# A change to a kernel

A Trainium2 kernel in raw Bass. Each change is traced through the code before it is run; then its result is given, and at the end why.

## The inputs

From the reference program:

~~~python
D_MODEL = 1024
BATCH = 1
SEQ = 128
DEPTH = 2
DEC_BATCH = 1
DEC_SEQ = 128
PAST_LEN = 128
GRID_W = 64
HEAD_DIM = 64
A_HEADS = 6
A_KV_HEADS = 2
A_GROUP = A_HEADS // A_KV_HEADS
WINDOW = 128
B_HEADS = 4
B_DK = 64
B_DV = 64
CHUNK = 64
F_BIAS = 3.0
C_HEADS = 6
C_Q_RANK = 256
C_KV_RANK = 128
C_NOPE = 64
C_ROPE = 32
C_QK = C_NOPE + C_ROPE
C_V = 64
A_Q = A_HEADS * HEAD_DIM
A_KV = A_KV_HEADS * HEAD_DIM
B_QK = B_HEADS * B_DK
B_V = B_HEADS * B_DV
C_OUT = C_HEADS * C_V
D_MIX = A_Q + B_V + C_OUT
IN_SIZES = (A_Q, A_KV, A_KV, B_QK, B_QK, B_V, B_V, 4 * B_HEADS, C_Q_RANK, C_KV_RANK, C_ROPE)
IN_SPLITS = tuple(sum(IN_SIZES[:i + 1]) for i in range(len(IN_SIZES) - 1))
D_IN = sum(IN_SIZES)
D_FF = 2816
N_EXPERTS = 8
TOP_K = 2
D_FF_EXPERT = 3584
N_DENSE = (DEPTH + 1) // 2
N_MOE = DEPTH // 2
Q_BLOCK = 128
ROPE_THETA = 10000.0
EPS = 1e-6
NEG_INF = -1e30
kernel_name = 'hybrid_diffusion_swa_mlstm_mla_step'
~~~

The reference program's inputs, by name, type and shape:

~~~text
x_prompt: float32 [1, 128, 1024]
x_sample: float32 [1, 128, 1024]
c: float32 [1, 1024]
cache_swa_k: float32 [1, 2, 128, 2, 64]
cache_swa_v: float32 [1, 2, 128, 2, 64]
cache_mla_ckv: float32 [1, 2, 128, 128]
cache_mla_krope: float32 [1, 2, 128, 32]
state_mlstm_C: float32 [1, 2, 2, 4, 64, 64]
state_mlstm_n: float32 [1, 2, 2, 4, 64]
state_mlstm_m: float32 [1, 2, 2, 4]
c_ctx: float32 [1024]
ada_w: float32 [2, 1024, 6144]
ada_b: float32 [2, 6144]
norm1_g: float32 [2, 1024]
norm2_g: float32 [2, 1024]
w_in: float32 [2, 1024, 2096]
a_qn_g: float32 [2, 64]
a_kn_g: float32 [2, 64]
a_sink: float32 [2, 6]
b_gate_b: float32 [2, 16]
b_hn_g: float32 [2, 64]
c_qa_g: float32 [2, 256]
c_kva_g: float32 [2, 128]
c_wuq: float32 [2, 256, 576]
c_wukv: float32 [2, 128, 768]
c_qn_g: float32 [2, 96]
c_kn_g: float32 [2, 96]
w_out: float32 [2, 1024, 1024]
ffn_w1: float32 [1, 1024, 2816]
ffn_w3: float32 [1, 1024, 2816]
ffn_w2: float32 [1, 2816, 1024]
moe_router: float32 [1, 1024, 8]
moe_w1: float32 [1, 8, 1024, 3584]
moe_w3: float32 [1, 8, 1024, 3584]
moe_w2: float32 [1, 8, 3584, 1024]
~~~

## The kernel

This version passes the check below. Parts that the changes do not touch are left out, as marked.

~~~python
import concourse.bass as bass
from concourse import mybir
from contextlib import ExitStack
import numpy as np
D = 1024
TOK = 128
DEPTH = 2
KD = D // 128
HD = 64
A_H, A_KV, A_G = 6, 2, 3
B_H = 4
C_H, C_NOPE, C_ROPE, C_V = 6, 64, 32, 64
# ... lines 13 to 16 left out
D_FF, N_EXP, D_FFE = 2816, 8, 3584
# ... lines 18 to 83 left out
def build_program(nc, I, O):
    f32, i32, u32, f32r = mybir.dt.float32, mybir.dt.int32, mybir.dt.uint32, mybir.dt.float32r
    ALU, ACT, AX = mybir.AluOpType, mybir.ActivationFunctionType, mybir.AxisListType
    ctx = ExitStack()
    with ctx:
        def sb(name, shape, dt=f32):
            return ctx.enter_context(nc.sbuf_tensor(name, shape, dt))
        def sem(name):
            return ctx.enter_context(nc.semaphore(name))
        ring = sb("ring", [128, N_SLOT, SLOT])
        x = sb("x", [128, 2, D])
        xr = sb("xr", [128, 2, D])
        xnT = sb("xnT", [128, 2, KD, TOK])
# ... lines 97 to 108 left out
        modT = sb("modT", [128, 4, KD, 2])
        modS = sb("modS", [128, 2, KD, 2])
        cT32 = sb("cT32", [128, KD, 32])
        ngT = sb("ngT", [128, 4 * KD])
        router = sb("router", [128, KD, N_EXP])
# ... lines 114 to 120 left out
        bias = sb("bias", [128, 2, 512])
# ... lines 122 to 127 left out
        MOD = nc.dram_tensor("gate_rows", (DEPTH, 2, 2, 2 * D), f32).ap()
        PS = ctx.enter_context(nc.psum_tensor("PS", [128, 8, 512], f32))
# ... lines 130 to 137 left out
        def bank(b, n=512, parts=128, a=0):
            return PS[0:parts, b, a:a + n]
        def banks(b, n, parts=128):
            return PS[0:parts, :, :].rearrange("p b n -> p (b n)")[:, b * 512:b * 512 + n]
        ident = K("ident")
        def to_all(column):
            return column.broadcast_to([column.shape[0], 128])
        ones = to_all(K("s_le_t")[:, 127:128])
# ... lines 146 to 148 left out
        xn_flat = xnT[:, :, :, :].rearrange("p s k t -> p (s k t)")
        hid_e = xn_flat[:, 0:FE]
        hid = [xn_flat[:, 0:512], xn_flat[:, 512:1024]]
        y_e = xn_flat[:, 1024:2048]
# ... lines 153 to 158 stand in the diff
        n_done = zeros[:, 0:1]
        row_x = sb("row_x", [128, 2, 2], i32)
        row_y = sb("row_y", [128, 2, 2], i32)
        XY = nc.dram_tensor("expert_rows", (2 * N_EXP + 1, 128, D), f32).ap()
        def num_(s):
            return xr[:, s, 0:520]
        def sig_(s):
            return xr[:, s, 520:776]
# ... lines 167 to 188 left out
        xe_hi = parts[:, 6 * SLOT:6 * SLOT + 1024].rearrange("p (k t) -> p k t", k=KD)
        xe_lo = parts[:, 6 * SLOT + 1024:7 * SLOT].rearrange("p (k t) -> p k t", k=KD)
        t_hi = parts[:, 7 * SLOT:7 * SLOT + FE]
        t_lo = parts[:, 7 * SLOT + FE:8 * SLOT]
        cols = {}
        at = 0
        for name, w in (("var", 18), ("rs", 18), ("tmp", 18), ("bits", 18), ("mx", 6), ("nm", 6), ("ls", 6), ("es", 6), ("sq", 6),
# ... lines 196 to 202 stand in the diff
        MFB = sb("MFB", [8, 3, 128])
        def c_(s, name, n=None):
            a, w = cols[name]
            return SM(s, a, n or w)
# ... lines 207 to 326 left out
        for f in range(N_FE):
            expert_order += [(kind, f, i) for kind in ("w1", "w3") for i in range(PIECES[f])]
            if f:
                expert_order += [("w2", f - 1, i) for i in range(PIECES[f - 1])]
        expert_order += [("w2", N_FE - 1, i) for i in range(PIECES[N_FE - 1])]
# ... lines 332 to 335 left out
        slot_full = [sem(f"slot_full{i}") for i in range(N_SLOT)]
        slot_used = sem("slot_used")
        hi_ready = sem("hi_ready")
        split_done = sem("split_done")
        first_in, x_in = sem("first_in"), sem("x_in")
        small_in = [sem(f"small_in{l}") for l in range(DEPTH)]
# ... lines 342 to 348 stand in the diff
        setup_T, c_ready, ng_ready, zeros_ready = sem("setup_T"), sem("c_ready"), sem("ng_ready"), sem("zeros_ready")
        names = ["modrow_ready", "turned", "mod_ready", "turned_out", "rows_h", "turned_h", "out_h", "mod_h",
                 "ssq_ready", "xr_ready", "xr_T", "xnT_a", "xnT_d", "x_done",
                 "h_ready",
                 "qkA_ready", "TA", "TA_ready", "SA", "nmA", "PA", "PTA", "PTA_a", "PTA_d", "OA", "oA",
                 "cn_ready", "TC", "TC_ready", "C_mm", "C_heads", "C_headsx", "C_sq", "qkC_ready", "TC1", "TC1_a",
                 "TC1_d", "TC2", "TC2_a", "SC", "nmC", "PC", "PTC", "PTC_a", "PTC_d", "OC", "oC",
                 "absf_ready", "log_ready", "lf_ready", "bc_T", "u_ready", "qkB_T", "uT_S", "run_ready", "M_mm",
# ... lines 357 to 363 stand in the diff
        Q = {n: sem(n) for n in names}
        def summed(eng, n, it=None):
# ... lines 366 to 368 left out
        def _(sp):
            for n, (_, pieces) in enumerate(loads):
# ... lines 371 to 373 left out
                elif m >= 0:
# ... lines 375 to 393 left out
            sp.wait_ge(Q["pass_ready"], 1)
# ... lines 395 to 397 left out
            for s, name in ((0, "y_prompt"), (1, "y_sample")):
                sp.wait_ge(Q["x_done"], 7 + s)
                sp.dma_start(O[name][0], x[:, s, :]).then_inc(y_out, 16)
            sp.wait_ge(y_out, 32)
# ... lines 402 to 407 left out
        def _(pool):
# ... lines 409 to 436 left out
            for l in range(DEPTH):
# ... lines 438 to 453 left out
                if l:
                    pool.wait_ge(Q["x_done"], 4)
                for j in range(2):
                    g = 3 * l + 1 + j
                    pool.wait_ge(Q["modrow_ready"], g + 1)
                    for s in range(2):
                        pool.dma_start(MOD[l, j, s, :].rearrange("(j c) -> j c", j=4), modrow[s:128:32, g % 2, :]).then_inc(mod_put, 16)
# ... lines 461 to 471 stand in the diff
                    pool.indirect_dma_start(XY.rearrange("b p c -> (b p) c"),
                                            bass.IndirectOffsetOnAxis(row_x[:, s, j:j + 1].bitcast(u32), 0),
                                            xr[:, s, :], None).then_inc(xe_put, 16)
            pool.wait_ge(xe_put, 16 * 4)
            pool.wait_ge(Q["pass_ready"], 1)
            last = pool.value_load(n_pass[0:1, 1:2], min_val=N_EXP - 1, max_val=2 * N_EXP - 1)
            with pool.Fori(0, last) as it:
                pool.wait_ge(Q["gather_mm"], it * 2 + 2)
                pool.dma_start(xr[:, 0, :], XY[bass.ds(it + 1, 1), :, :].rearrange("b p c -> p (b c)")).then_inc(xe_in, 16)
# ... lines 481 to 493 left out
        def _(pe):
            mm, tr = nc.tensor.matmul, nc.tensor.transpose
            def wait(name, v):
                pe.wait_ge(Q[name], v)
# ... lines 498 to 508 left out
            def T(out, src):
                k = src.shape[0]
                return tr(out, src, ident[0:k, 0:k])
            pe.wait_ge(first_in, 16 * N_FIRST)
            T(bank(0, 2 * KD), crow[:, :])
            T(bank(1, 4 * KD), ngrow[:, :]).then_inc(setup_T, 1)
# ... lines 515 to 582 left out
            def norm_T(l, j, s):
                wait("xr_ready", 4 * l + 2 * j + s + 1)
                for k in range(KD):
                    last = T(bank(4 * s + k // 4, 128, a=128 * (k % 4)), xr[:, s, 128 * k:128 * k + 128])
                last.then_inc(Q["xr_T"], 1)
            def norm_done(l, j, s):
                wait("xnT_a", 4 * l + 2 * j + s + 1)
                wait("xnT_d", 4 * l + 2 * j + s + 1)
# ... lines 591 to 603 left out
            def scores_softmax_out(l, s, X, qT, kT, v, n_kt):
# ... lines 605 to 611 left out
                last.then_inc(Q["S" + X], 1)
                yield
                wait("P" + X, u + 1)
# ... lines 615 to 617 left out
                last.then_inc(Q["PT" + X], 1)
                yield
                wait("PT" + X + "_a", u + 1)
                wait("PT" + X + "_d", u + 1)
# ... lines 622 to 627 left out
                last.then_inc(Q["O" + X], 1)
# ... lines 629 to 659 left out
            def group_B(l, s):
# ... lines 661 to 693 left out
                if s == 0:
# ... lines 695 to 698 left out
                    mm(out[:, :, 4:8], to_all(ident[:, 0:1]), m16[:, :, 4:8], start=True, stop=True).then_inc(Q["last_mm"], 1)
# ... lines 700 to 778 left out
            def out_proj(l, s):
# ... lines 780 to 782 left out
                last.then_inc(Q["o_T"], 1)
# ... lines 784 to 805 left out
            def dense_ffn():
# ... lines 807 to 841 left out
                norm_T(0, 1, 1)
# ... lines 843 to 851 left out
                    if f < N_FF - 1:
                        down(f - 1)
                down(N_FF - 2, (0,))
# ... lines 855 to 880 stand in the diff
                                last = mm(bank(2 + half, 128, a=128 * k), xr[:, s, a:a + 128], P[:, s, :],
                                          start=(s == 0), stop=(s == 1))
                        last.then_inc(Q["gather_mm"], 1)
                def take():
                    for half in range(2):
                        for k in range(4):
# ... lines 887 to 895 stand in the diff
                def expert(it, final):
                    def wait_it(name, per, v):
# ... lines 898 to 902 left out
                    def up(kind, f):
# ... lines 904 to 906 left out
                        per = KD // PIECES[f]
                        for i in range(PIECES[f]):
                            if f == 0 and kind == "w1" and i in (0, PIECES[0] // 2):
# ... lines 910 to 973 left out
            for l in range(DEPTH):
# ... lines 975 to 983 left out
                for i in range(10 if l else 0):
                    next(in0)
                    if i == 3:
                        norm_T(l, 0, 1)
# ... lines 988 to 993 left out
                norm_T(l, 1, 0)
                next(out1)
                next(out1)
# ... lines 997 to 1005 stand in the diff
        def _(act):
            A = nc.scalar.activation
            chain = [0]
            def wait(name, v):
                act.wait_ge(Q[name], v)
            def link(ins):
                chain[0] += 1
                ins.then_inc(act_chain, 1)
                act.wait_ge(act_chain, chain[0])
            for dst, src, s in ((crow[0:KD, :], I["c_ctx"].rearrange("(k p) -> k p", p=128), first_in),
                                (crow[KD:2 * KD, :], I["c"].rearrange("a (k p) -> (a k) p", p=128), first_in),
                                (cst[:, :], I["consts"], first_in),
                                (ngrow[0:2 * KD, :], I["norm1_g"].rearrange("l (k p) -> (l k) p", p=128), first_in),
                                (ngrow[2 * KD:4 * KD, :], I["norm2_g"].rearrange("l (k p) -> (l k) p", p=128), first_in),
                                (x[:, 0, :], I["x_prompt"][0], x_in), (x[:, 1, :], I["x_sample"][0], x_in)):
# ... lines 1021 to 1035 left out
            def c_parts():
                act.wait_ge(setup_T, 1)
                act.wait_ge(zeros_ready, 3)
                A(cT32[:, :, 0:2], bank(0, 2 * KD).rearrange("p (s k) -> p k s", s=2), ACT.Silu).then_inc(c_ready, 1)
            def split_hi(n):
                act.wait_ge(slot_full[n % N_SLOT], full_at[n])
                act.wait_ge(slot_used, hi_after[n] + 1)
                A(hi_part[n], slot(n), ACT.Copy).then_inc(hi_ready, 1)
# ... lines 1044 to 1060 left out
            def norm(l, j, s):
                nu = 4 * l + 2 * j + s
                if nu >= 2:
# ... lines 1064 to 1070 stand in the diff
                if nu < 2:
                    wait("mod_h", 1)
                else:
                    wait("mod_ready", 2 * l + j + 1)
                for k in range(4):
                    last = A(xnT[:, s, k, :], bank(4 * s, 128, a=128 * k), ACT.Identity,
                             scale=modS[:, j, k, s:s + 1], bias=modT[:, 2 * j, k, s:s + 1])
                last.then_inc(Q["xnT_a"], 1)
                if nu in (2, 3):
                    wait("xnT_a", nu + 1)
                    wait("o_T", 2)
                    act.wait_ge(out_sem[0], 16 * 4)
                    act.wait_ge(state_out[0], 16 * 3)
                    A(a_hi[:, 0:4, 128 * s:128 * s + 128], xnT[:, s, 0:4, :], ACT.Copy).then_inc(Q["xs_hi"], 1)
            def in_proj(l, s):
                for n in range(5):
# ... lines 1087 to 1089 left out
                    A(h[:, s, c0:c1], bank(in_bank(l, s, n), c1 - c0), ACT.Copy).then_inc(Q["h_ready"], 1)
                    yield
            def softmax(l, s, X, scale, n_kt):
                u = 2 * l + s
                wait("nm" + X, u + 1)
                p = R(s, SQ, 6 * n_kt * 128)
                w = 128 * n_kt
                for hi in range(6):
                    last = A(p[:, w * hi:w * hi + w], banks(4 * s + hi // 3 * 2, 3 * w)[:, w * (hi % 3):w * (hi % 3) + w], ACT.Exp,
                             bias=c_(s, "nm")[:, hi:hi + 1],
                             scale=scale if X == "A" else c_(s, "sq")[:, hi:hi + 1], accum_out=c_(s, "ls")[:, hi:hi + 1])
                if X == "A":
                    last = A(c_(s, "es"), c_(s, "es"), ACT.Exp)
                last.then_inc(Q["P" + X], 1)
                yield
                wait("PT" + X, u + 1)
                n = 512 * n_kt
                A(R(s, QK, n), banks(4 * s, n), ACT.Copy).then_inc(Q["PT" + X + "_a"], 1)
                yield
                yield
            def group_A(l, s):
# ... lines 1111 to 1113 left out
                A(R(s, QKT, n), banks(4 * s, n), ACT.Copy).then_inc(Q["TA_ready"], 1)
                yield
                yield from softmax(l, s, "A", HD ** -0.5, 1 + s)
            def gates_B(l, s):
# ... lines 1118 to 1120 left out
                A(expl, expl, ACT.Ln, bias=1.0).then_inc(Q["log_ready"], 1)
            def group_B(l, s):
                u = 2 * l + s
                wait("bc_T", u + 1)
                A(R(s, QKT, 512), bank(4 * s + 1), ACT.Copy).then_inc(Q["qkB_T"], 1)
# ... lines 1126 to 1132 left out
                A(sig_(s), h[:, s, BO:BO + 256], ACT.Exp, scale=-1.0).then_inc(Q["E_ready"], 1)
# ... lines 1134 to 1138 left out
                if s == 0:
# ... lines 1140 to 1142 left out
                    A(st[:, 260:520], bank(0, 260, 64), ACT.Copy).then_inc(Q["state_copied"], 1)
                yield
            def group_C(l, s):
# ... lines 1146 to 1148 left out
                A(R(s, QKT, 384 + 128 * s), bank(b0 + 3, 384 + 128 * s), ACT.Copy).then_inc(Q["TC_ready"], 1)
# ... lines 1150 to 1175 left out
                A(R(s, SQ, nh * 96), R(s, QK, nh * 96), ACT.Square).then_inc(Q["C_sq"], 1)
# ... lines 1177 to 1182 left out
                if s == 1:
                    wait("TC2", l + 1)
                    A(R(s, QKT + 2048, 256, 96), bank(b0, 256, 96), ACT.Copy, scale=gcol[:, l, 1:2]).then_inc(Q["TC2_a"], 1)
                yield from softmax(l, s, "C", C_QK ** -0.5, 1 + s)
            def out_proj(l, s):
                wait("o_T", 2 * l + s + 1)
                A(oT(s)[:, 0:512], bank(4 * s), ACT.Copy).then_inc(Q["oT_a"], 1)
# ... lines 1190 to 1204 left out
            def dense_ffn():
                act.wait_ge(zeros_ready, 4)
                for f in range(N_FF):
                    for b in range(3 * f, min(3 * f + 3, 2 * N_EXP + 1)):
                        act.dma_start(XY[b].rearrange("p (a c) -> p a c", a=8),
                                      zeros[:, :].unsqueeze(1).broadcast_to([128, 8, 128])).then_inc(zero_put, 16)
# ... lines 1211 to 1218 left out
                    split_hi(first["w2", f])
                    for s in range(2):
                        wait("hid_T", 2 * f + s + 1)
                        if f >= 2:
                            summed(act, first["w2", f - 2])
                        A(ft_hi[:, s, 256 * (f % 2):256 * (f % 2) + 256], bank(2 * (f % 2) + s, 256), ACT.Copy)\
                            .then_inc(Q["hT_hi"], 1)
                    if f + 2 < N_FF:
                        split_hi(first["up", f + 2, 0])
            def routing():
# ... lines 1229 to 1238 stand in the diff
                if not first:
                    act.wait_ge(slot_used, it * PER_EXPERT + (n - N_HI + 1))
                A(w_hi(j), slot(n), ACT.Copy).then_inc(hi_ready, 1)
            def expert_x(it):
                for half in range(2):
                    act.wait_ge(Q["gather_mm"], it * 2 + (half + 1))
                    A(xe_hi[:, 4 * half:4 * half + 4, :].rearrange("p k t -> p (k t)"), bank(2 + half), ACT.Copy)\
                        .then_inc(Q["xe_hi"], 1)
            def experts():
                act.wait_ge(Q["pass_ready"], 1)
                last = act.value_load(n_pass[0:1, 1:2], min_val=N_EXP - 1, max_val=2 * N_EXP - 1)
                expert_x(0)
                act.wait_ge(Q["zeroed"], 1)
                def expert(it, final):
                    def wait_it(name, per, v):
                        act.wait_ge(Q[name], it * per + v)
                    def turned(f):
# ... lines 1256 to 1258 left out
                        A(t_hi[:, 0:WIDE[f]], banks(6, WIDE[f]), ACT.Copy).then_inc(Q["e_hT_hi"], 1)
                    def silu(f):
# ... lines 1261 to 1263 left out
                        A(hid_e[:, 0:WIDE[f]], banks(0, WIDE[f]), ACT.Silu).then_inc(Q["e_silu"], 1)
                    for j, (kind, f, i) in list(enumerate(expert_order))[AHEAD:]:
# ... lines 1266 to 1268 left out
                        if j == AHEAD + 2:
                            act.wait_ge(slot_used, it * PER_EXPERT + W0)
                            act.wait_ge(y_put, it * 16 + 16)
                            A(y_e[:, 0:512], bank(4), ACT.Copy).then_inc(Q["y_a"], 1)
                        if final and j == AHEAD + 8:
                            act.wait_ge(y_put, last * 16 + 32)
                            A(n_done, ident[:, 0:1], ACT.Copy).then_inc(Q["y_all"], 1)
# ... lines 1276 to 1292 left out
                A(hotT, bank(2, 256), ACT.Copy).then_inc(Q["hotT_ready"], 1)
            modulation()
            ada = chunks(EARLY)
            for l in range(DEPTH):
# ... lines 1297 to 1308 left out
                if l == 1:
                    for i in range(KD + 1):
# ... lines 1311 to 1320 left out
                    expert_hi(0, 0, True)
                norm_out(l, 1, 0)
                if l == 0:
# ... lines 1324 to 1337 stand in the diff
        @block.vector
        def _(dve):
            v = nc.vector
            TT, TS, STT, RED = v.tensor_tensor, v.tensor_scalar, v.scalar_tensor_tensor, v.tensor_reduce
            chain = [0]
            def wait(name, n):
                dve.wait_ge(Q[name], n)
            def link(ins):
                chain[0] += 1
                ins.then_inc(dve_chain, 1)
                dve.wait_ge(dve_chain, chain[0])
# ... lines 1349 to 1369 left out
            v.memset(bias[:, :, :], 0.0).then_inc(zeros_ready, 1)
            v.memset(zeros[:, :], 0.0).then_inc(zeros_ready, 1)
            def gains():
                dve.wait_ge(setup_T, 1)
                v.tensor_copy(ngT[:, :], bank(1, 4 * KD)).then_inc(ng_ready, 1)
# ... lines 1375 to 1380 left out
            def rows_out(g):
                summed(dve, first["ada", g, KD - 1])
                dve.wait_ge(adab_in[g % 2], 32 * (g // 2 + 1) + (32 if g % 2 == 0 else 0))
                if g >= 2:
                    wait("turned", g - 1)
                    if (g - 2) % 3:
                        dve.wait_ge(gate_in, 32 * gates_by(g - 2))
                TT(modrow[:, g % 2, :], bank(ada_banks(g)[0]), bias[:, g % 2, :], ALU.add).then_inc(Q["modrow_ready"], 1)
            def first_out(half):
# ... lines 1390 to 1392 left out
                TT(modrow[:, 0, r], bank(6, 256), bias[:, 0, r], ALU.add).then_inc(Q["modrow_ready" if half else "rows_h"], 1)
# ... lines 1394 to 1401 left out
                STT(modS[:, 0, k, :], modT[:, 1, k, :], 1.0, gains_0, ALU.add, ALU.mult)\
                    .then_inc(Q["mod_ready" if half else "mod_h"], 1)
            def gates_by(g):
                return 2 * (g // 3) + g % 3
            def columns_out(g):
# ... lines 1407 to 1413 left out
                if i != 1:
# ... lines 1415 to 1417 left out
                    STT(modS[:, j, :, :], modT[:, 2 * j + 1, :, :], 1.0, gains_l, ALU.add, ALU.mult).then_inc(Q["mod_ready"], 1)
            def chunks(g):
                while True:
                    for _ in range(KD - 1):
# ... lines 1422 to 1433 left out
            def norm(l, j, s):
                nu = 4 * l + 2 * j + s
# ... lines 1436 to 1442 stand in the diff
                wait("mod_ready", 2 * l + j + 1)
                for k in range(4, KD):
                    last = TS(xnT[:, s, k, :], bank(4 * s + 1, 128, a=128 * (k - 4)),
                              modS[:, j, k, s:s + 1], modT[:, 2 * j, k, s:s + 1], ALU.mult, ALU.add)
                last.then_inc(Q["xnT_d"], 1)
                if nu in (2, 3):
                    wait("xnT_d", nu + 1)
                    wait("o_T", 2)
                    wait("xs_hi", s + 1)
                    t = slice(128 * s, 128 * s + 128)
                    link(v.tensor_copy(a_hi[:, 4:8, t], xnT[:, s, 4:8, :]))
                    TT(a_lo[:, :, t], xnT[:, s, :, :], a_hi[:, :, t].bitcast(f32), ALU.subtract).then_inc(Q["xs_ready"], 1)
            def rope(x_, out, cos, sin, n, half, tmp):
                x1, x2 = x_[:, :, 0:half], x_[:, :, half:2 * half]
                c = cos.unsqueeze(1).broadcast_to([128, n, half])
# ... lines 1458 to 1464 left out
            def softmax(l, s, X, scale, n_kt):
                u = 2 * l + s
                w = 128 * n_kt
                wait("S" + X, u + 1)
# ... lines 1469 to 1471 left out
                if X == "A":
# ... lines 1473 to 1475 left out
                    TS(c_(s, "nm"), c_(s, "mx"), -1.0, None, ALU.mult).then_inc(Q["nm" + X], 1)
                else:
                    STT(c_(s, "nm"), c_(s, "mx"), -1.0, c_(s, "sq"), ALU.mult, ALU.mult).then_inc(Q["nm" + X], 1)
                yield
                wait("P" + X, u + 1)
# ... lines 1481 to 1483 left out
                wait("PT" + X, u + 1)
                n, all_ = 512 * n_kt, 768 * n_kt
                v.tensor_copy(R(s, QK + n, all_ - n), banks(4 * s, all_)[:, n:all_]).then_inc(Q["PT" + X + "_d"], 1)
                yield
                wait("O" + X, u + 1)
                a = 0 if X == "A" else 640
                TT(o[:, s, a:a + 384].rearrange("p (h d) -> p h d", d=HD), bank(4 * s + 3, 384).rearrange("p (h d) -> p h d", d=HD),
                   c_(s, "rinv").unsqueeze(2).broadcast_to([128, 6, HD]), ALU.mult).then_inc(Q["o" + X], 1)
# ... lines 1492 to 1524 left out
            def gates_B(l, s):
                wait("h_ready", 10 * l + 5 * s + 4)
                link(TT(c_(s, "g16"), h[:, s, BG:BG + 16], G(l, "b_gate_b"), ALU.add))
                STT(two(s, "absf"), gates_of(s, 1), -1.0, gates_of(s, 1), ALU.mult, ALU.max).then_inc(Q["absf_ready"], 1)
# ... lines 1529 to 1532 left out
            def log_gates_B(l, s):
                wait("log_ready", 2 * l + s + 1)
                STT(two(s, "lf"), gates_of(s, 1), 0.0, two(s, "expl"), ALU.min, ALU.subtract).then_inc(Q["lf_ready"], 1)
# ... lines 1536 to 1639 left out
            def group_C(l, s):
# ... lines 1641 to 1659 left out
                TS(c_(s, "sq"), r[:, 0:6], C_QK ** -0.5, None, ALU.mult)
# ... lines 1661 to 1663 left out
                last = TS(R(s, QKT + 1024, 512, 96), banks(4 * s, n, 96)[:, 1024:1536], gcol[:, l, 2 * s + 1:2 * s + 2], None, ALU.mult)
                if s == 1:
                    last = TS(R(s, QKT + 1536, 512, 96), banks(4 * s, n, 96)[:, 1536:2048], gcol[:, l, 1:2], None, ALU.mult)
# ... lines 1667 to 1669 left out
            def residual(l, j, s, n, src, tmp):
                xs = x[:, s, 512 * n:512 * n + 512]
                link(TT(tmp, src, gate[:, s, j, 512 * n:512 * n + 512], ALU.mult))
                last = TT(xs, xs, tmp, ALU.add)
# ... lines 1674 to 1679 stand in the diff
                wait("o_T", 2 * l + s + 1)
                v.tensor_copy(oT(s)[:, 512:1024], bank(4 * s + 1)).then_inc(Q["oT_d"], 1)
                yield
                for _ in range(4):
                    yield
            def residuals(l, s):
                for n in range(2):
                    if n == 0:
                        dve.wait_ge(gate_in, 32 * gates_by(3 * l + 1))
# ... lines 1689 to 1706 left out
            def dense_ffn():
                for f in range(N_FF):
# ... lines 1709 to 1723 left out
                    if f + 1 < N_FF:
                        split_lo(first["w2", f])
                for s in range(2):
                    if s == 0:
                        wait("down_mm", 1)
                    else:
                        summed(dve, first["w2", N_FF - 1])
                    for n in range(2):
                        if s == 0 and n == 0:
                            dve.wait_ge(gate_in, 32 * gates_by(2))
                        residual(0, 1, s, n, bank(4 + 2 * s + n), hid[0])
            def routing():
                def two(name, n):
# ... lines 1737 to 1745 stand in the diff
                for s in range(2):
                    last = v.max_index(c_(s, "i8").bitcast(u32), c_(s, "v8"), c_(s, "lg"))
                v8 = two("v8", 2)
                TT(two("e2", 1), v8[:, :, 1:2], v8[:, :, 0:1], ALU.subtract).then_inc(Q["gap_ready"], 1)
                wait("gap_ready", 1)
                link(v.tensor_copy(two("if", 2), two("i8", 2).bitcast(u32)))
                iota8 = K("iota8").unsqueeze(1).broadcast_to([128, 2, N_EXP])
                i1, i2 = two("if", 1), two("if", 2)[:, :, 1:2]
                TT(two("eq", 8), iota8, i2.broadcast_to([128, 2, N_EXP]), ALU.is_equal)
                link(TT(two("sel", 8), iota8, i1.broadcast_to([128, 2, N_EXP]), ALU.is_equal))
                wait("gap_exp", 1)
                link(TS(two("w1", 1), two("e2", 1), 1.0, None, ALU.add))
# ... lines 1758 to 1779 stand in the diff
                    dve.wait_ge(slot_used, it * PER_EXPERT + (W0 + j - 3 + 1))
                TT(w_lo(j, 3), slot(W0 + j), w_hi(j).bitcast(f32), ALU.subtract).then_inc(split_done, 1)
            def expert_x(it):
                for half in range(2):
                    dve.wait_ge(Q["xe_hi"], it * 2 + (half + 1))
                    k = slice(4 * half, 4 * half + 4)
                    TT(xe_lo[:, k, :].rearrange("p k t -> p (k t)"), bank(2 + half),
                       xe_hi[:, k, :].rearrange("p k t -> p (k t)").bitcast(f32), ALU.subtract).then_inc(Q["xe_ready"], 1)
            def experts():
                posm, pj, rj, gap = [small[:, :, cols[n][0]:cols[n][0] + cols[n][1]] for n in ("posm", "pj", "rj", "gap")]
                one, both = [small[:, :, cols[n][0]:cols[n][0] + 8] for n in ("eq", "sel")]
# ... lines 1791 to 1793 left out
                RED(pj[:, :, 0], both, AX.X, ALU.add)
                link(RED(pj[:, :, 1], one, AX.X, ALU.add))
                link(TT(pj[:, :, 0], pj[:, :, 0], pj[:, :, 1], ALU.subtract))
                TS(gap, pj, TOK - 0.5, float(N_EXP * TOK - TOK), ALU.is_gt, ALU.mult)
# ... lines 1798 to 1804 stand in the diff
                last = dve.value_load(n_pass[0:1, 1:2], min_val=N_EXP - 1, max_val=2 * N_EXP - 1)
                expert_x(0)
                def last_rows():
                    link(TS(c_(0, "ssq"), c_(0, "cnt"), float(N_EXP * TOK), -float(TOK), ALU.mult, ALU.add))
                    link(TS(pj, rj, c_(0, "ssq"), None, ALU.subtract))
                    link(TS(gap, pj, -0.5, None, ALU.is_lt))
                    link(STT(rj, rj, float(TOK), gap, ALU.add, ALU.mult))
                    v.tensor_copy(row_y[:, :, :], rj).then_inc(Q["rows_y"], 1)
                def last_sum(i):
                    s = i // 4
                    ys, zs = got[s]
                    if i % 4 == 0:
                        dve.wait_ge(gate_in, 32 * gates_by(5))
# ... lines 1818 to 1831 left out
                def expert(it, final):
# ... lines 1833 to 1838 left out
                    def gated(f):
                        wait_it("e_silu", N_FE, f + 1)
                        summed(dve, W0 + expert_at["w3", f, PIECES[f] - 1], it)
                        TT(hid_e[:, 0:WIDE[f]], hid_e[:, 0:WIDE[f]], banks(2, WIDE[f]), ALU.mult).then_inc(Q["e_hid"], 1)
# ... lines 1843 to 1883 left out
                for n in range(2):
                    a = slice(512 * n, 512 * n + 512)
                    for s in range(2):
                        wait("back_mm", 2 * n + s + 1)
                        ins = TT(x[:, s, a], x[:, s, a], bank(2 * s + n), ALU.add)
                        if n == 1:
                            ins.then_inc(Q["x_done"], 1)
            modulation()
            ada = chunks(EARLY)
            for l in range(DEPTH):
                if l == 1:
                    norm(l, 0, 0)
                norm_out(l, 0, 0)
                if l == 1:
                    norm(l, 0, 1)
                norm_out(l, 0, 1)
                if l == 1:
                    for i in range(KD + 1):
# ... lines 1902 to 1907 left out
                mixer(l, ada)
                dve.wait_ge(state_out[l], 16 * 3)
# ... lines 1910 to 1915 stand in the diff
                    if l == 0:
                        split_lo(first["up", 0, j])
# ... lines 1918 to 1928 stand in the diff
                    experts()
INPUTS = ['x_prompt', 'x_sample', 'c', 'cache_swa_k', 'cache_swa_v', 'cache_mla_ckv', 'cache_mla_krope',
          'state_mlstm_C', 'state_mlstm_n', 'state_mlstm_m', 'c_ctx', 'ada_w', 'ada_b', 'norm1_g', 'norm2_g', 'w_in',
          'a_qn_g', 'a_kn_g', 'a_sink', 'b_gate_b', 'b_hn_g', 'c_qa_g', 'c_kva_g', 'c_wuq', 'c_wukv', 'c_qn_g',
          'c_kn_g', 'w_out', 'ffn_w1', 'ffn_w3', 'ffn_w2', 'moe_router', 'moe_w1', 'moe_w3', 'moe_w2']
OUTPUTS = [("y_prompt", (1, TOK, D)), ("y_sample", (1, TOK, D)),
# ... lines 1935 to 1950 left out
~~~

## The check

Each version is built for the chip and then run in the instruction-level simulator with its race detector on. The run must end, and the outputs must be finite and agree with the reference within bounds. A version can fail by a data race, a semaphore race, a deadlock, NaN or inf, wrong values, a read of memory that it has not written, or a refusal by the build. The simulator fills memory that was never written with NaN and refuses most reads of bytes that still belong to an earlier tile.

## Change 1, to the kernel above

~~~diff
--- before.py
+++ after.py
@@ -153,6 +153,8 @@
         y_gated = [y_e, hid_e]
         hot = bias[:, 0, 0:256].rearrange("p (s t) -> p s t", s=2)
         hotT = bias[:, 0, 256:512]
+        g_row = bias[:, :, :].rearrange("p a c -> p (a c)")
+        scale_row, shift_row = o[:, 0, :], o[:, 1, :]
         hot_2 = bias[:, 1, 0:256].rearrange("p (s t) -> p s t", s=2)
         got = [(o[:, 0, :], modrow[:, :, :].rearrange("p a c -> p (a c)")), (o[:, 1, :], xr[:, 1, :])]
         zeros = sb("zeros", [128, 128])
@@ -196,7 +198,7 @@
                         ("g16", 16), ("absf", 8), ("expl", 8), ("lf", 8), ("m16", 16), ("u", 8), ("em", 8), ("a", 8),
                         ("mo", 8), ("ws", 8), ("lg", 8), ("v8", 8), ("i8", 8), ("if", 2), ("sel", 8),
                         ("gap", 2), ("pj", 2), ("rj", 2), ("eq", 8), ("posm", 8),
-                        ("ssq", 1), ("e2", 1), ("w1", 1), ("w2", 1), ("cnt", 1), ("rinv", 6)):
+                        ("ssq", 1), ("e2", 1), ("w1", 1), ("w2", 1), ("cnt", 1), ("rinv", 6), ("tr", 8)):
             cols[name] = (at, w)
             at += w
         assert at <= 288
@@ -342,7 +344,7 @@
         adab_in = [sem(f"adab_in{i}") for i in range(2)]
         out_sem = [sem("out_sem0"), sem("out_sem1")]
         state_out = [sem("state_out0"), sem("state_out1")]
-        y_out, mod_put, gate_in = sem("y_out"), sem("mod_put"), sem("gate_in")
+        y_out, mod_put, gate_in, rowmod_in = sem("y_out"), sem("mod_put"), sem("gate_in"), sem("rowmod_in")
         zero_put, xe_put, xe_in, y_put = sem("zero_put"), sem("xe_put"), sem("xe_in"), sem("y_put")
         y_got = [sem("y_got0"), sem("y_got1")]
         dve_chain, act_chain = sem("dve_chain"), sem("act_chain")
@@ -357,7 +359,7 @@
                  "Earg_ready", "E_ready", "last_mm", "WT_ready", "ws_arg", "ws_ready", "kw_ready", "num_mm",
                  "state_copied", "num_read", "o_T", "oT_a", "oT_d",
                  "up_mm", "down_mm", "silu_ready", "hid_ready", "hid_T", "hT_hi", "hT_ready", "xs_hi", "xs_ready",
-                 "xn_T", "xn_a", "xn_d", "logits_mm", "gap_ready", "gap_exp", "sel_ready", "pos_mm", "pass_ready",
+                 "xn_T", "xn_a", "xn_d", "x_half", "x_T", "xs1_a", "xs1_d", "logits_mm", "cnt_mm", "cnt_read", "gap_ready", "gap_exp", "sel_ready", "pos_mm", "pass_ready",
                  "P_ready", "rows_ready", "gather_mm", "xe_hi", "xe_ready", "e_silu", "e_hid", "e_T", "e_hT_hi", "e_hT",
                  "y_a", "y_d", "y_all", "zeroed", "rows_y", "hot_ready", "hot_T", "hotT_ready", "y_half",
                  "y_last", "back_mm"]
@@ -461,11 +463,16 @@
                     pool.wait_ge(mod_put, 32 * (2 * l + j + 1))
                     for s in range(2):
                         pool.dma_start(gate[:, s, j, :], MOD[l, j, s:s + 1, D * j:D * j + D].broadcast_to([128, D])).then_inc(gate_in, 16)
+            pool.wait_ge(Q["o_T"], 3)
+            pool.dma_start(scale_row, MOD[1, 1, 1:2, 0:D].broadcast_to([128, D])).then_inc(rowmod_in, 16)
+            pool.dma_start(g_row, I["norm2_g"][1:2, :].broadcast_to([128, D])).then_inc(rowmod_in, 16)
+            pool.wait_ge(Q["o_T"], 4)
+            pool.dma_start(shift_row, MOD[1, 0, 1:2, D:2 * D].broadcast_to([128, D])).then_inc(rowmod_in, 16)
             pool.wait_ge(zero_put, 16 * (2 * N_EXP + 1))
             pool.dma_start(XY[0, :, 0:128], zeros[:, :]).then_inc(y_put, 16)
             pool.wait_ge(y_put, 16)
             pool.wait_ge(Q["rows_ready"], 1)
-            pool.wait_ge(Q["xn_a"], 2)
+            pool.wait_ge(Q["xn_a"], 1)
             pool.wait_ge(Q["xn_d"], 2)
             for s in range(2):
                 for j in range(2):
@@ -855,26 +862,49 @@
                 turn(N_FF - 1)
                 down(N_FF - 2, (1,))
                 down(N_FF - 1)
-            def logits(s):
-                norm_done(1, 1, s)
+            def logits_0():
+                norm_done(1, 1, 0)
                 for k in range(KD):
-                    last = mm(bank(4 * s + 2, N_EXP), xnT[:, s, k, :], router[:, k, :],
+                    last = mm(bank(2, N_EXP), xnT[:, 0, k, :], router[:, k, :], start=(k == 0), stop=(k == KD - 1))
+                last.then_inc(Q["logits_mm"], 1)
+            def raw_T(half):
+                if half == 0:
+                    wait("x_half", 1)
+                else:
+                    wait("x_done", 6)
+                for k in range(4):
+                    a = 512 * half + 128 * k
+                    last = T(bank(4 + half, 128, a=128 * k), x[:, 1, a:a + 128])
+                last.then_inc(Q["x_T"], 1)
+            def shift_logits():
+                for k in range(KD):
+                    last = mm(bank(2, N_EXP, a=N_EXP), to_all(modT[:, 2, k, 1:2]), router[:, k, :],
                               start=(k == 0), stop=(k == KD - 1))
                 last.then_inc(Q["logits_mm"], 1)
+            def raw_logits():
                 for k in range(KD):
-                    last = T(bank(4 * s + k // 4, 128, a=128 * (k % 4)), xnT[:, s, k, :])
+                    if k == 0:
+                        wait("xs1_a", 1)
+                    elif k == 4:
+                        wait("xs1_d", 1)
+                    last = mm(bank(6, N_EXP), xnT[:, 1, k, :], router[:, k, :], start=(k == 0), stop=(k == KD - 1))
+                last.then_inc(Q["logits_mm"], 1)
+            def back_T():
+                for k in range(KD):
+                    last = T(bank(k // 4, 128, a=128 * (k % 4)), xnT[:, 0, k, :])
                 last.then_inc(Q["xn_T"], 1)
             def routing():
                 wait("sel_ready", 1)
                 sel = [c_(0, "sel"), c_(1, "sel")]
                 mm(bank(3, 8), K("s_lt_t"), sel[0], start=True, stop=True)
                 mm(bank(3, 8, a=8), K("s_lt_t"), sel[1], start=True, stop=False)
-                mm(bank(3, 8, a=8), ones, sel[0], start=False, stop=True)
-                mm(bank(3, 8, a=16), ones, sel[0], start=True, stop=False)
-                mm(bank(3, 8, a=16), ones, sel[1], start=False, stop=True).then_inc(Q["pos_mm"], 1)
+                mm(bank(3, 8, a=8), ones, sel[0], start=False, stop=True).then_inc(Q["pos_mm"], 1)
+                mm(bank(7, 8), ones, sel[0], start=True, stop=False)
+                mm(bank(7, 8), ones, sel[1], start=False, stop=True).then_inc(Q["cnt_mm"], 1)
             def experts():
                 def gather():
                     for half in range(2):
+                        wait("xn_d", half + 1)
                         for k in range(4):
                             for s in range(2):
                                 a = 512 * half + 128 * k
@@ -887,9 +917,9 @@
                             a = 512 * half + 128 * k
                             last = T(bank(2 + half, 128, a=128 * k), xr[:, 0, a:a + 128])
                         last.then_inc(Q["gather_mm"], 1)
-                wait("xn_a", 2)
-                wait("xn_d", 2)
+                wait("xn_a", 1)
                 wait("P_ready", 1)
+                wait("cnt_read", 1)
                 gather()
                 wait("pass_ready", 1)
                 last = pe.value_load(n_pass[0:1, 1:2], min_val=N_EXP - 1, max_val=2 * N_EXP - 1)
@@ -997,9 +1027,12 @@
                 if l == 0:
                     dense_ffn()
                 else:
-                    logits(0)
-                    norm_T(l, 1, 1)
-                    logits(1)
+                    raw_T(0)
+                    logits_0()
+                    raw_T(1)
+                    shift_logits()
+                    raw_logits()
+                    back_T()
                     routing()
                     experts()
         @block.scalar
@@ -1064,7 +1097,14 @@
                     wait("x_done", nu - 1)
                 elif nu == 0:
                     act.wait_ge(x_in, 32)
-                A(xr[:, s, :], x[:, s, :], ACT.Square, accum_out=c_(s, "ssq")).then_inc(Q["ssq_ready"], 1)
+                A(g_row if nu == 7 else xr[:, s, :], x[:, s, :], ACT.Square, accum_out=c_(s, "ssq"))\
+                    .then_inc(Q["ssq_ready"], 1)
+            def raw_out():
+                wait("x_T", 1)
+                wait("mod_ready", 4)
+                for k in range(4):
+                    last = A(xnT[:, 1, k, :], bank(4, 128, a=128 * k), ACT.Copy, scale=modS[:, 1, k, 1:2])
+                last.then_inc(Q["xs1_a"], 1)
             def norm_out(l, j, s):
                 nu = 4 * l + 2 * j + s
                 wait("xr_T", nu + 1)
@@ -1229,10 +1269,9 @@
                 wait("gap_ready", 1)
                 a = cols["e2"][0]
                 A(small[:, :, a:a + 1], small[:, :, a:a + 1], ACT.Exp).then_inc(Q["gap_exp"], 1)
-                rows_back(1)
-            def rows_back(s):
-                wait("xn_T", s + 1)
-                A(xr[:, s, 0:512], bank(4 * s), ACT.Copy).then_inc(Q["xn_a"], 1)
+            def rows_back():
+                wait("xn_T", 1)
+                A(xr[:, 0, :], banks(0, 1024), ACT.Copy).then_inc(Q["xn_a"], 1)
             def expert_hi(it, j, first=False):
                 n = W0 + j
                 act.wait_ge(slot_full[n % N_SLOT], it * FULL_PER_EXPERT + (filled[n % N_SLOT] + 16 * (j // N_SLOT + 1)))
@@ -1324,14 +1363,14 @@
                     dense_start()
                 else:
                     expert_hi(0, 1, True)
+                    raw_out()
                 norm(l, 1, 1)
-                if l == 1:
-                    rows_back(0)
-                norm_out(l, 1, 1)
                 if l == 0:
+                    norm_out(l, 1, 1)
                     dense_ffn()
                     exp_ln_table()
                 else:
+                    rows_back()
                     routing()
                     nc.scalar.preload_act_table(ACT.Silu)
                     experts()
@@ -1436,7 +1475,22 @@
                 wait("ssq_ready", nu + 1)
                 link(TS(c_(s, "var", 1), c_(s, "ssq"), 1.0 / D, EPS, ALU.mult, ALU.add))
                 r = rsqrt(s, 1)
-                TS(xr[:, s, :], x[:, s, :], r, None, ALU.mult).then_inc(Q["xr_ready"], 1)
+                if nu < 7:
+                    TS(xr[:, s, :], x[:, s, :], r, None, ALU.mult).then_inc(Q["xr_ready"], 1)
+            def row_scale():
+                dve.wait_ge(rowmod_in, 16 * 3)
+                link(STT(scale_row, scale_row, 1.0, g_row, ALU.add, ALU.mult))
+            def rows_1(n, scaled):
+                a = slice(512 * n, 512 * n + 512)
+                if scaled:
+                    return STT(xr[:, 1, a], xr[:, 1, a], c_(1, "rs", 1), shift_row[:, a], ALU.mult, ALU.add)
+                return TT(xr[:, 1, a], x[:, 1, a], scale_row[:, a], ALU.mult)
+            def raw_out():
+                wait("x_T", 2)
+                wait("mod_ready", 4)
+                for k in range(4, KD):
+                    last = TS(xnT[:, 1, k, :], bank(5, 128, a=128 * (k - 4)), modS[:, 1, k, 1:2], None, ALU.mult)
+                last.then_inc(Q["xs1_d"], 1)
             def norm_out(l, j, s):
                 nu = 4 * l + 2 * j + s
                 wait("xr_T", nu + 1)
@@ -1674,6 +1728,9 @@
                 if n == 1:
                     last.then_inc(Q["x_done"], 1)
                     wait("x_done", 4 * l + 2 * j + s + 1)
+                elif (l, j, s) == (1, 0, 1):
+                    last.then_inc(Q["x_half"], 1)
+                    wait("x_half", 1)
                 else:
                     link(last)
             def out_proj(l, s):
@@ -1737,9 +1794,10 @@
                     a = cols[name][0]
                     return small[:, :, a:a + n]
                 wait("logits_mm", 2)
-                for s in range(2):
-                    last = v.tensor_copy(c_(s, "lg"), bank(4 * s + 2, N_EXP))
-                link(last)
+                v.tensor_copy(c_(0, "lg"), bank(2, N_EXP))
+                link(v.tensor_copy(c_(1, "tr"), bank(2, N_EXP, a=N_EXP)))
+                wait("logits_mm", 3)
+                link(STT(c_(1, "lg"), bank(6, N_EXP), c_(1, "rs", 1), c_(1, "tr"), ALU.mult, ALU.add))
                 for s in range(2):
                     last = v.max(c_(s, "v8"), c_(s, "lg"))
                 link(last)
@@ -1758,22 +1816,23 @@
                 link(v.reciprocal(two("w1", 1), two("w1", 1)))
                 link(TT(two("w2", 1), two("w1", 1), two("e2", 1), ALU.mult))
                 TT(two("sel", 8), two("sel", 8), two("eq", 8), ALU.add).then_inc(Q["sel_ready"], 1)
-                rows_back(1)
+                link(rows_1(1, False))
+                rows_1(0, True).then_inc(Q["xn_d"], 1)
                 wait("sel_ready", 1)
                 wait("pos_mm", 1)
-                RED(c_(0, "cnt"), bank(3, 8, a=16), AX.X, ALU.max)
                 posm = two("posm", 8)
                 link(STT(posm, bank(3, 16).rearrange("p (s e) -> p s e", s=2), 1.0, two("sel", 8), ALU.add, ALU.mult))
                 link(TS(posm, posm, -1.0, None, ALU.add))
                 for s in range(2):
                     last = TS(P[:, s, :], K("iota"), c_(s, "posm")[:, 0:1], None, ALU.is_equal)
                 last.then_inc(Q["P_ready"], 1)
+                wait("cnt_mm", 1)
+                RED(c_(0, "cnt"), bank(7, 8), AX.X, ALU.max).then_inc(Q["cnt_read"], 1)
+                rows_1(1, True).then_inc(Q["xn_d"], 1)
+                wait("cnt_read", 1)
                 link(TS(c_(0, "cnt"), c_(0, "cnt"), float(TOK), 1.0, ALU.is_gt, ALU.add))
                 link(TS(n_pass[:, 1:2], c_(0, "cnt"), float(N_EXP), -1.0, ALU.mult, ALU.add))
                 v.tensor_copy(n_pass[:, 0:1], c_(0, "cnt")).then_inc(Q["pass_ready"], 1)
-            def rows_back(s):
-                wait("xn_T", s + 1)
-                v.tensor_copy(xr[:, s, 512:1024], bank(4 * s + 1)).then_inc(Q["xn_d"], 1)
             def expert_lo(it, j, first=False):
                 dve.wait_ge(hi_ready, it * PER_EXPERT + (N_SPLIT + j + 1))
                 if not first:
@@ -1798,7 +1857,7 @@
                 link(STT(rj, chosen, float(TOK), pj, ALU.mult, ALU.add))
                 link(TT(rj, rj, gap, ALU.add))
                 v.tensor_copy(row_x[:, :, :], rj).then_inc(Q["rows_ready"], 1)
-                wait("xn_a", 2)
+                wait("xs1_a", 1)
                 v.memset(banks(4, 1024), 0.0).then_inc(Q["zeroed"], 1)
                 wait("zeroed", 1)
                 wait("pass_ready", 1)
@@ -1910,6 +1969,8 @@
                 out1 = out_proj(l, 1)
                 next(out1)
                 norm(l, 1, 0)
+                if l == 1:
+                    row_scale()
                 norm_out(l, 1, 0)
                 left = residuals(l, 1)
                 for j in range(2):
@@ -1918,11 +1979,12 @@
                     else:
                         expert_lo(0, j, True)
                     next(left)
+                if l == 1:
+                    link(rows_1(0, False))
+                    raw_out()
                 norm(l, 1, 1)
-                if l == 1:
-                    rows_back(0)
-                norm_out(l, 1, 1)
                 if l == 0:
+                    norm_out(l, 1, 1)
                     dense_ffn()
                 else:
                     routing()
~~~

### Trace

1. Hunks in order.
- Views: `g_row` is all of `bias` (1024 columns), `scale_row` is `o[:, 0, :]`, `shift_row` is `o[:, 1, :]`.
- Column `tr` (8) joins `small`. New semaphores: `rowmod_in`, `x_half`, `x_T`, `xs1_a`, `xs1_d`, `cnt_mm`, `cnt_read`.
- Pool: three DMAs fill the row views; the scatter wait on `xn_a` becomes 1.
- PE: `logits(0)`, `norm_T(1,1,1)` and `logits(1)` become `raw_T` (banks 4, 5), `logits_0` (bank 2), `shift_logits` (bank 2, columns 8:16), `raw_logits` (bank 6) and `back_T` (banks 0, 1). Counts move to bank 7. `gather` waits on `xn_d` per half.
- ACT: the Square of unit 7 goes to `g_row`; `raw_out` is added; `rows_back` becomes one copy of banks 0 and 1.
- DVE: `row_scale`, `rows_1`, `raw_out`, a new logits sum, and a moved count reduction.

2. Space. The columns sum to 72 + 30 + 80 + 50 + 22 + 5 + 6 + 8 = 273, within `assert at <= 288`. The other new names are views or semaphores.

3. Are the DRAM slices the right rows? `gate` reads `MOD[l, j, s, D*j : D*j+D]`, so group 3l+1 holds gate 1 and then shift 2, and group 3l+2 holds scale 2 and then gate 2. `MOD[1, 1, 1:2, 0:D]` is therefore scale 2 of the sample and `MOD[1, 0, 1:2, D:2 * D]` its shift 2. Both reads follow `pool.wait_ge(mod_put, 32 * (2 * l + j + 1))`, 128 at the last trip.

4. May the DMAs overwrite `o` and `bias`? `o[:, 0]` is written after `o_T` 3, the transpose of unit (1,0), and `o[:, 1]` after `o_T` 4. The last `bias` reader is `rows_out(5)`, whose `TT` raises `modrow_ready` to 6; Pool waited for g + 1 = 6 in the l=1, j=1 trip. These bytes are free by then.

5. Can `row_scale` deadlock on `rowmod_in` 48? It needs Pool past `o_T` 4. DVE itself already ran `next(out1)`, which begins `wait("o_T", 2 * l + s + 1)` = 4. The groups Pool needs precede `mod_ready` 4, which DVE itself raises in `mixer`, before `row_scale`. No cycle. The three increments sum to 48, and the full total is waited for.

6. ACT writes `g_row` at nu = 7. DVE read it in `link(STT(scale_row, ...))`, finished before the residual that raises `x_done` to 6; ACT waits `x_done` nu - 1 = 6. The later `hot` writes on DVE follow `ssq_ready` 8. Ordered both ways.

7. Residual handshake. For (1,0,1), n=0 increments `x_half` and waits for it, replacing `link`; the chain count is not advanced, so it stays consistent. n=1 gives `x_done` 4+0+1+1 = 6. PE `raw_T(0)` waits `x_half` 1 and `raw_T(1)` waits `x_done` 6. The output-projection banks are in left-out lines, so whether half 1 sits in bank 4 cannot be read; nothing printed shows that it does.

8. `raw_out`. ACT waits `x_T` 1 and reads bank 4 while PE may write bank 5 or 2: different banks. DVE waits `x_T` 2 and reads bank 5. Each scales by `modS[:, 1, k, 1:2]` after `mod_ready` 4. PE waits `xs1_a` before k=0 and `xs1_d` before k=4. Old readers of `xnT[:, 1]` include the layer-1 input projection, long before on PE, and DVE's `tail_B(1, 1)`, which ends before `x_half`. `Copy` with a column scale already stands in `TC2_a`, and `TS` with `None` is a form already in use.

9. Does the second group in bank 2 spoil the first? `shift_logits` starts with `start=True`, which, by the PSUM page of the Trainium skill, clears bits and not data. `logits_0` is complete, so its columns 0:8 stay. DVE reads bank 2 only after `logits_mm` 2, when PE has moved to bank 6. `modT` is visible to PE through `norm_done(1,1,0)`, whose writers had `mod_ready` 4. The stationary operand is the same stride-0 form as `ones`.

10. Is the algebra right? The logits are rs · Σ x(1+scale)g·router + Σ shift·router. The `STT` takes bank 6 times `rs` plus `tr`: one PSUM input, legal. The rows are x·`scale_row`, then times `rs` plus `shift_row`, the same expression. It is suspicious that `c_(1, "rs", 1)` stands in for `rsqrt`'s return, whose body is left out; the column name and width agree, and no printed line rewrites it before use. The old consumer read `r` straight after the call, so completion is covered there.

11. `xr[:, 1]`. `link(rows_1(0, False))` precedes routing; `link(rows_1(1, False))` precedes both scaled halves. Scaled half 0 gives `xn_d` 1, half 1 gives 2. PE gathers half 0 after 1 and half 1 after 2; Pool scatters both after 2. ACT no longer touches `xr[:, 1]`.

12. `xr[:, 0]`. ACT copies banks 0 and 1 after `xn_T` 1. PE's read of the old rows finished under `xr_T` 7, waited for in `norm_out(1,1,0)`. `back_T` overwrites banks 0 and 1 after `norm_done(1,1,0)` covered both readers. PE and Pool both wait `xn_a` 1.

13. Routing cycle check. PE: bank 3 groups, `pos_mm`, bank 7, `cnt_mm`; then `xn_a`, `P_ready`, `cnt_read`, gather half 0, `xn_d` 2, half 1. DVE: `xn_d` 1, `sel_ready`, `pos_mm`, `P_ready`, `cnt_mm`, `cnt_read`, `xn_d` 2, `pass_ready`. ACT: `raw_out`, Square, `xn_T`, `gap_ready`. Every wait has an earlier producer.

14. Banks at the handover. Gather writes bank 3 after `P_ready`, which follows the `posm` read; bank 2 was read before `sel_ready`; bank 6 likewise; bank 7 is guarded by `cnt_read`. The zero memset of banks 4 and 5 waits `xs1_a` for ACT's bank 4 read, and DVE's own bank 5 read has `xs1_d` behind PE's later steps. In bank 3 the `ones` matmul continues the `a=8` group with no new start between.

15. Removed waits. `xr_T`, `xr_ready`, `xnT_a` and `xnT_d` now end at 7. No printed wait asks for 8 in layer 1; `norm_T(1,1,1)` and `norm_out(1,1,1)` are gone on all three engines. `got` reuses `o` and `xr[:, 1]` only in the expert passes, after `pass_ready`, which follows the last `shift_row` read.

16. Weighing. No fault follows from the printed lines. The riskiest new access is ACT's Square into `g_row` over bytes a DMA filled and DVE reads; the `link` in `row_scale` together with `x_done` 6 closes it. What remains is the unseen body of `rsqrt` and the unseen projection banks. The forecast is a pass.

Verdict before the run: it passes the check (chance of passing: 83 in 100).

### Result

The version passed the check.

## Why change 1 passed

A near version failed with a data race:

~~~text
PsumBankConflict: PSUM bank conflict (core 0): DVE READ(PS) and the earlier PE WRITE(PS) both use PSUM bank 3, partitions 0-31, and nothing orders them: the earlier instruction is PE instruction #1931 and engine DVE is only synchronized with PE instructions through #1929.
Prior Instruction I-3285 :  PE Matmult out=[dt.float32@PS_set+1552:[[4096, 128], [1, 8]]] in=[dt.float32@small_set+512:[[576, 128], [1, 8]], dt.float32@cst_set+255:[[1000, 128], [0, 128]]] start_tensor_calc=False stop_tensor_calc=True tile_size=(128, 128) tile_position=(0, 0)  update:S[cnt_mm]++1
[cut]
~~~

From that version to this one:

~~~diff
--- before.py
+++ after.py
@@ -900,6 +900,6 @@
                 mm(bank(3, 8, a=8), K("s_lt_t"), sel[1], start=True, stop=False)
                 mm(bank(3, 8, a=8), ones, sel[0], start=False, stop=True).then_inc(Q["pos_mm"], 1)
-                mm(bank(3, 8, a=16), ones, sel[0], start=True, stop=False)
-                mm(bank(3, 8, a=16), ones, sel[1], start=False, stop=True).then_inc(Q["cnt_mm"], 1)
+                mm(bank(7, 8), ones, sel[0], start=True, stop=False)
+                mm(bank(7, 8), ones, sel[1], start=False, stop=True).then_inc(Q["cnt_mm"], 1)
             def experts():
                 def gather():
@@ -1828,5 +1828,5 @@
                 last.then_inc(Q["P_ready"], 1)
                 wait("cnt_mm", 1)
-                RED(c_(0, "cnt"), bank(3, 8, a=16), AX.X, ALU.max).then_inc(Q["cnt_read"], 1)
+                RED(c_(0, "cnt"), bank(7, 8), AX.X, ALU.max).then_inc(Q["cnt_read"], 1)
                 rows_1(1, True).then_inc(Q["xn_d"], 1)
                 wait("cnt_read", 1)
~~~

Most breakable place: the bank split in `routing()`. PE raises `pos_mm` on the last matmul of the position groups, then runs two count matmuls. DVE passes `wait("pos_mm", 1)` and reads `bank(3, 16)` for `posm`, while nothing holds it for the counts. What keeps this right is `mm(bank(7, 8), ones, ...)`: the counts use another bank. DVE reads them after `cnt_mm`, and `cnt_read` holds PE's gather.

The near version kept the counts in `bank(3, 8, a=16)`. Its message names the write that updates `cnt_mm`: PE #1931 at offset 1552 = 3 × 512 + 16. DVE was synchronized only through #1929, two instructions earlier, which by the issue order is the `pos_mm` matmul. The message does not name the DVE read; it is likely the `posm` STT. Columns 0:16 and 16:24 are disjoint, but the conflict is judged by bank, and the Trainium skill's PSUM page says the chip does so by bank and 32-partition quadrant.

Before the change the counts also stood in bank 3, but there `pos_mm` was raised on the last count matmul, so DVE's one wait covered all of them.

The trace in hindsight. The forecast was right. Steps 13 and 14 come nearest the deciding point: 13 lists "bank 3 groups, `pos_mm`, bank 7, `cnt_mm`", and 14 closes the posm read against the gather and bank 7 by `cnt_read`. Neither says that DVE's `posm` read may overlap the count matmuls, so that bank 7 is what separates them; the closing step names `g_row` as the riskiest access instead. Recounts agree: 273 columns, `mod_put` 128, `rowmod_in` 48, `x_done` 6, unit semaphores ending at 7. Steps 7 and 10 rest on left-out lines (projection banks, the body of `rsqrt`); the pass settles both for the simulator. Bank 7's earlier readers were not traced.

To carry over. When a completion increment is moved earlier in a run of matmuls so that a Vector read can start sooner, check that every matmul still to come writes a PSUM bank or 32-partition quadrant other than the one being read, or waits for that read; disjoint columns of one bank are not enough.
